# A change to a kernel

A Trainium2 kernel in raw Bass. Each change is traced through the code before it is run; then its result is given, and at the end why.

## The inputs

From the reference program:

~~~python
D_MODEL = 1024
BATCH = 1
SEQ = 256
DEPTH = 2
N_A = DEPTH // 2
N_B = DEPTH - N_A
H_A = 4
DK_A = D_MODEL // H_A
DV_A = 2 * DK_A
WIDTH_A = H_A * DV_A
CHUNK = 128
ROPE_BASE_A = 10000.0
H_B = 16
QK_NOPE = 128
QK_ROPE = 64
V_HEAD = 128
Q_LORA = 768
KV_LORA = 512
WIDTH_B = H_B * V_HEAD
Q_BLOCK = 128
ROPE_BASE_B = 10000.0
IN_A = H_A * DK_A * 2 + WIDTH_A + WIDTH_A
IN_B = Q_LORA + WIDTH_B
DEEPNORM_ALPHA = (2.0 * DEPTH) ** 0.25
DEEPNORM_BETA = (8.0 * DEPTH) ** -0.25
DEPTH_2 = 1
CHUNK_2 = 64
D_RNN = 1024
RNN_BLOCKS = 16
RNN_BLOCK_DIM = D_RNN // RNN_BLOCKS
CONV_WIDTH = 4
LRU_C = 8.0
N_HEADS = 16
N_KV_HEADS = 4
HEAD_DIM = 64
D_ATTN = N_HEADS * HEAD_DIM
D_KV = N_KV_HEADS * HEAD_DIM
IDX_HEADS = 8
IDX_DIM = 64
TOPK_MAX = 256
D_FF = 4 * D_MODEL
N_BRANCHES = 2
EPS = 1e-6
SPLITS = (D_RNN, D_RNN, D_ATTN, D_KV, D_KV, IDX_HEADS * IDX_DIM, IDX_DIM, IDX_HEADS, N_BRANCHES * D_MODEL)
_drawn_inputs = setup_inputs
def setup_inputs(seed=0):
    out = dict(first_inputs(seed))
    for name, value in second_inputs(seed + 1).items():
        if name != "x":
            out[name + "_2"] = value
    return out
def setup_inputs(seed=0):
    import zlib
    import numpy as np
    out = dict(_drawn_inputs(seed))
    spreads = {}
    factors = {'b_q_norm': 8.0,
     'kv_norm': 8.0,
     'norm1_w_2': 3.254,
     'rg_ba_2': 8.0,
     'rg_bx_2': 8.0,
     'q_norm_w_2': 8.0,
     'k_norm_w_2': 8.0,
     'idx_k_norm_w_2': 4.378,
     'gate_b_2': 8.0,
     'norm2_w_2': 3.208}
    for name, (base, spread) in spreads.items():
        noise = np.random.default_rng([zlib.crc32(name.encode()), seed]).standard_normal(out[name].shape)
        drawn = base * np.exp(spread * noise) if base else spread * noise
        out[name] = __import__('jax').numpy.asarray(drawn.astype(out[name].dtype))
    for name, factor in factors.items():
        out[name] = (out[name] * factor).astype(out[name].dtype)
    return out
~~~

## The kernel

This version passes the check below. Parts that the changes do not touch are left out, as marked.

~~~python
import numpy as np
import concourse.bass as bass
from concourse import mybir
F32 = mybir.dt.float32
F32R = mybir.dt.float32r
ACT = mybir.ActivationFunctionType
ALU = mybir.AluOpType
AX = mybir.AxisListType
P = 128
D = 1024
S = 256
NT = S // P
# ... lines 13 to 15 left out
HB, NOPE, ROPE, VH = 16, 128, 64, 128
# ... lines 17 to 25 left out
DFF = 4096
SCALE_C = float(DC) ** -0.5
IDX_SCALE = (float(ID) ** -0.5) * (float(IH) ** -0.5)
NH = HC + HKV + 1
COLUMNS = ("b_q_norm", "kv_norm", "norm1_w_2", "rg_ba_2", "rg_bx_2", "rg_lambda_2", "conv_b_2", "gate_b_2", "norm2_w_2")
COLUMNS_C = (("norm1_w_2", 8), ("norm2_w_2", 8), ("rg_ba_2", 8), ("rg_bx_2", 8), ("rg_lambda_2", 8), ("conv_b_2", 8),
# ... lines 32 to 52 stand in the diff
    "b_squared", "b_qlat", "b_lat", "b_xr", "b_rotated", "b_kr", "b_gate", "b_scored", "b_pmax", "b_masked", "b_pexp", "b_p",
    "b_pturned", "b_pT", "b_valued", "b_og", "b_oT_hi", "b_oT_lo", "b_qn", "b_cos", "b_sin", "b_qr", "b_kn", "b_v",
    "c_sq", "c_total", "c_h0", "c_h1", "c_drain_a", "c_drain_v", "c_kw_hi", "c_kw_lo", "c_sp_in", "c_sp_exp", "c_zeros",
    "c_ikw_mm", "c_ikw", "c_heads", "c_conv0", "c_conv", "small_mm", "small_read", "ix_acc", "selected",
    "rec_ix", "rec_exp", "rec_root", "rec_sum", "rec_u", "rec_scan", "rec_y", "rec_yhi", "rec_ylo", "gelu", "g_tanh",
    "g_mixed", "sc_mm", "sc_in", "sc_max", "sc_exp", "sc_inv", "pt_mm", "pt_in", "val_mm", "c_out",
# ... lines 59 to 73 left out
def landed(u):
    return 16 * (u // RING + (0 if u % RING < FIRST else 1))
# ... lines 76 to 80 left out
        self.T, self.V, self.A, self.G, self.SP = nc.tensor, nc.vector, nc.scalar, nc.gpsimd, nc.sync
# ... lines 82 to 85 left out
        self.ps = nc.alloc_psum_tensor("ps", [P, 8, 512], F32)
# ... lines 87 to 106 left out
    k.tmp = [norms[:, 1 + n, :] for n in range(2)]
    k.ident = k.place("ident", [P, P])
    k.top = (k.top + 63) // 64 * 64
    k.raw = [k.place(f"w_raw{r}", [P, SLOT]) for r in range(RING)]
    k.hi = k.place("w_hi_ring", [P, RING, SLOT], F32R)
    k.lo = k.place("w_lo_ring", [P, RING, SLOT], F32R)
    k.res = k.place("res", [P, NT, D])
    k.xT = [k.place("xT_hi", [P, KD, S], F32R), k.place("xT_lo", [P, KD, S], F32R)]
# ... lines 115 to 174 left out
    k.c_columns, k.vec, at = columns, {}, 0
    for name, n in COLUMNS_C:
        k.vec[name], at = columns[:, at:at + n], at + n
# ... lines 178 to 205 left out
def load(k, u, src):
    if u >= RING:
        wait_lo(k, k.SP, u - RING)
    k.SP.dma_start(k.raw[u % RING][:, 0:src.shape[-1]], src).then_inc(k.s[f"w_landed{u % RING}"], 16)
def sp_program(k):
    d, s = k.d, k.s
    for n in range(2):
        tiles, cols = slice(4 * n, 4 * n + 4), slice(n * SLOT // 2, (n + 1) * SLOT // 2)
# ... lines 214 to 216 left out
        cols = slice(n * SLOT // 2, (n + 1) * SLOT // 2)
        k.SP.dma_start(k.raw[1][:, cols], d["a_w_in"][0, 1][:, cols]).then_inc(s[f"w_first{2 + n}"], 16)
    k.SP.dma_start(k.a_rope[:, :, :], d["k_ropeA"]).then_inc(s["ropeA_in"], 16)
    for h in range(HA):
        for n in range(6):
            if h or n >= FIRST:
                load(k, U_RET + 6 * h + n, d["a_w_in"][h, n])
            if h == 0 and n == 4:
                k.SP.dma_start(k.a_decay[:, :, :], d["k_decay"]).then_inc(s["decay_in"], 16)
                k.SP.dma_start(k.ident[:, :], d["k_ident"]).then_inc(s["ident_in"], 16)
    k.SP.dma_start(k.res[:, :, :], d["x"][0].rearrange("(t p) n -> p t n", p=P)).then_inc(s["res_x"], 16)
# ... lines 228 to 232 left out
    for pair in range(HB // 2):
# ... lines 234 to 255 left out
    for t in range(NT):
        k.SP.wait_ge(s["ff_done"], NT + t + 1)
        k.SP.dma_start(k.out[0, t * P:(t + 1) * P, 512:D], k.res[:, t, 512:D]).then_inc(s["out1"], 16)
# ... lines 259 to 264 left out
def mm3(k, out, lhs, rhs, start, stop):
    (lh, ll), (rh, rl) = lhs, rhs
    k.T.matmul(out, lh, rh, start=start, stop=False, skip_group_check=True)
    k.T.matmul(out, lh, rl, start=False, stop=False, skip_group_check=True)
    return k.T.matmul(out, ll, rh, start=False, stop=stop, skip_group_check=True)
def weights(k, u, nk, cols):
    wait_lo(k, k.T, u)
    return parts(k, u, nk, cols)
def parts(k, u, nk, cols):
    return [z[:, u % RING, 0:nk * cols].rearrange("p (k n) -> p k n", k=nk) for z in (k.hi, k.lo)]
def token_major(k, u, xT, k0, nk, cols, outs, first, last, ready=None):
    wh, wl = weights(k, u, nk, cols)
    for n in range(nk):
        if ready is not None and n % 2 == 0:
            k.T.wait_ge(k.s[ready[0]], ready[1] + (k0 + n) // 2 + 1)
        for t in range(NT):
            x = tuple(z[:, k0 + n, t * P:(t + 1) * P] for z in xT)
            m = mm3(k, outs[t], x, (wh[:, n, :], wl[:, n, :]), first and n == 0, last and n == nk - 1)
    m.then_inc(k.s["w_used"], 1)
def feature_major(k, u, xT, nk, cols, outs, ready=None):
    wh, wl = parts(k, u, nk, cols) if u < FIRST else weights(k, u, nk, cols)
    for part in (range(0, nk // 2), range(nk // 2, nk)):
        for c, out in enumerate(outs):
            for n in part:
                if ready is not None and c == 0 and n % 2 == 0:
                    k.T.wait_ge(k.s[ready[0]], ready[1] + n // 2 + 1)
                if u < FIRST and c == 0 and n % 2 == 0:
                    k.T.wait_ge(k.s["first_lo"], PIECES * u + n // 2 + 1)
                w = tuple(z[:, n, c * P:(c + 1) * P] for z in (wh, wl))
                m = mm3(k, out, w, tuple(z[:, n, :] for z in xT), n == 0 and c % 2 == 0, n == nk - 1)
# ... lines 295 to 321 stand in the diff
    for _ in range(16):
        T.matmul(ps[:, 7, :], k.a_warm[:, 0:P], k.a_warm[:, :], start=True, stop=True, skip_group_check=True)
# ... lines 324 to 330 stand in the diff
    pe_output(k, 1, U_BOUT, k.b_oT, pe_attention_hooks(k))
    pe_hybrid(k)
    pe_feed_forward(k)
def pe_retention(k, h):
    T, s, ps = k.T, k.s, k.ps
# ... lines 336 to 339 left out
    for half in range(2):
        feature_major(k, u + half, k.xT, KD, DKA, halves(ps[:, half, :]), ("x_lo", 0) if h == 0 and half == 0 else None)
# ... lines 342 to 351 left out
    token_major(k, u + 2, k.xT, 0, 4, 512, v_out, True, False)
    if h:
        pe_retention_scores(k, h)
    token_major(k, u + 3, k.xT, 4, 4, 512, v_out, False, True)
# ... lines 356 to 360 left out
    token_major(k, u + 4, k.xT, 0, 4, 512, g_out, True, False)
# ... lines 362 to 367 left out
    token_major(k, u + 5, k.xT, 4, 4, 512, g_out, False, True)
def pe_retention_scores(k, h):
    T, s = k.T, k.s
    T.wait_ge(s["a_rope"], h + 1)
    for e, cols in enumerate((slice(0, 2 * P), slice(2 * P, 3 * P))):
        for n in range(2):
            m = T.matmul(k.ps[:, 0, cols], k.a_qk[:, 2 + n, e * P:(e + 1) * P], k.a_qk[:, n, e * P:2 * P],
                         start=e == 0 and n == 0, stop=n == 1, skip_group_check=True)
    m.then_inc(s["a_scored"], 1)
def pe_turn_head(k, h, banks):
    if h == 0:
        k.T.wait_ge(k.s["ident_in"], 16)
    for n in range(2):
        b = k.ps[:, banks[n], :]
        for c in range(2):
            for t in range(NT):
                m = k.T.transpose(b[:, (2 * c + t) * P:(2 * c + t + 1) * P], k.a_o[:, t, (2 * n + c) * P:(2 * n + c + 1) * P],
                                  k.ident[:, :])
        m.then_inc(k.s["a_oturned"], 1)
def pe_retention_hooks(k):
    T, s = k.T, k.s
    def first():
        T.wait_ge(s["a_oT_lo"], 2 * (HA - 1))
        T.wait_ge(s["a_raw"], 2 * HA)
        T.wait_ge(s["a_sm"], HA)
# ... lines 393 to 400 left out
    return {0: [first], 3: [gates_read], 5: [last_head], 6: [last_split]}
def pe_output(k, layer, u, oT, hooks):
    for n in range(6):
# ... lines 404 to 406 left out
        token_major(k, u + n, oT, 4 * q, 4, 512, [k.ps[:, 2 * b + t, :] for t in range(NT)], q == 0, False)
    for hook in hooks.get(6, ()):
        hook()
    w = [weights(k, u + 6 + b, 4, 512) for b in range(2)]
    for t in range(NT):
        for b in range(2):
            for n in range(4):
                x = tuple(z[:, 12 + n, t * P:(t + 1) * P] for z in oT)
                m = mm3(k, k.ps[:, 2 * b + t, :], x, tuple(z[:, n, :] for z in w[b]), False, n == 3)
# ... lines 416 to 426 stand in the diff
        wh, wl = weights(k, U_DOWN + j, 2, DOWN)
        for n in range(2):
            first, last = j == 0 and n == 0, j == 3 and n == 1
            for t in range(NT):
                x = tuple(z[:, 2 * j + n, t * P:(t + 1) * P] for z in k.xT)
                mm3(k, ps[:, 4 + t, :], x, (wh[:, n, 0:KVL], wl[:, n, 0:KVL]), first, last)
            x = tuple(z[:, 2 * j + n, :] for z in k.xT)
            m = mm3(k, ps[:, 6, 0:S], (wh[:, n, KVL:DOWN], wl[:, n, KVL:DOWN]), x, first, last)
        m.then_inc(s["w_used"], 1)
    T.wait_ge(s["b_qlat"], 1)
    for n in range(3):
        pe_turn_pair(k, "qlat", n, lambda t, c: k.b_qlat[:, t, c * P:(c + 1) * P], ps[:, 1 + n, :])
def pe_scores(k, pair, h):
    T, s, ps, par = k.T, k.s, k.ps, pair % 2
# ... lines 441 to 449 left out
    for q, cols in enumerate((slice(0, P), slice(P, 3 * P))):
        out, qs, keys = ps[:, 5, cols], slice(q * P, (q + 1) * P), slice(0, (q + 1) * P)
        T.matmul(out, k.b_qn[:, par, h, qs], k.b_kn[:, par, h, keys], start=q == 0, stop=False, skip_group_check=True)
        m = T.matmul(out, k.b_qr[:, par, qs], k.b_kr[:, h, keys], start=False, stop=True, skip_group_check=True)
    m.then_inc(s["b_scored"], 1)
def pe_turn_p(k, pair, h):
    T, s, i = k.T, k.s, 2 * pair + h
# ... lines 457 to 459 left out
    for n in range(3):
        m = T.transpose(k.ps[:, 6, n * P:(n + 1) * P], k.b_p[:, h, n * P:(n + 1) * P], k.ident[:, :])
    m.then_inc(s["b_pturned"], 1)
def pe_values(k, pair, h):
    T, s, par, i = k.T, k.s, pair % 2, 2 * pair + h
# ... lines 465 to 467 left out
    out, cols = k.ps[:, 7, h * S:(h + 1) * S], slice(h * VH, (h + 1) * VH)
    T.matmul(out, k.b_v[:, par, 0, cols], k.b_pT[:, h, 0:2 * P], start=h == 0, stop=False, skip_group_check=True)
    T.matmul(out[:, P:2 * P], k.b_v[:, par, 1, cols], k.b_pT[:, h, 2 * P:3 * P], start=False, stop=True,
             skip_group_check=True).then_inc(s["b_valued"], 1)
def pe_pair(k, pair):
    T, s, ps = k.T, k.s, k.ps
# ... lines 474 to 477 left out
    if pair == 0:
# ... lines 479 to 483 left out
        T.wait_ge(s["turned_lo"], TURN["qlat"] + 3)
# ... lines 485 to 487 left out
    for n in range(2):
# ... lines 489 to 495 left out
        m.then_inc(s["w_used"], 1)
# ... lines 497 to 500 left out
    else:
        T.wait_ge(s["turned_lo"], TURN["lat"] + 2)
# ... lines 503 to 513 left out
    m.then_inc(s["w_used"], 1)
# ... lines 515 to 521 left out
    T, s, last = k.T, k.s, HB // 2 - 1
# ... lines 523 to 544 left out
def pe_to_features(k, i, name, t0):
    bank = pe_small_bank(k, i)
# ... lines 547 to 552 left out
def pe_index_scores(k, i, hd):
    bank = pe_small_bank(k, i)
    for q, cols in enumerate(QCOLS):
# ... lines 556 to 558 left out
def pe_recurrence_gates(k, i, n):
    bank = pe_small_bank(k, i)
    k.T.matmul(bank[:, 0:S], k.c_rgw[:, 0, n, :], k.c_xc[:, n, :], start=True, stop=True, skip_group_check=True)
    k.T.matmul(bank[:, S:2 * S], k.c_rgw[:, 1, n, :], k.c_xc[:, n, :], start=False, stop=True,
               skip_group_check=True).then_inc(k.s["small_mm"], 1)
def pe_attention_scores(k, g):
    T, s, ps = k.T, k.s, k.ps
# ... lines 566 to 569 left out
    for r in range(4):
        tile = 4 * (g // 2) + r
        T.matmul(ps[:, 4, r * P:(r + 1) * P], k.c_qT[:, tile, 0:P], k.c_kz[:, g, 0:P], start=r == 0, stop=True,
                 skip_group_check=True)
        m = T.matmul(ps[:, 5 + r // 2, (r % 2) * S:(r % 2 + 1) * S], k.c_qT[:, tile, P:2 * P], k.c_kz[:, g, :],
                     start=r % 2 == 0, stop=True, skip_group_check=True)
    m.then_inc(s["sc_mm"], 1)
def pe_attention_turn(k, g):
    T, s, ps = k.T, k.s, k.ps
# ... lines 579 to 582 left out
    for b, bank in enumerate(TURN_BANKS):
        for c in range(4):
            r, n = divmod(4 * b + c, 3)
            m = T.transpose(ps[:, bank, c * P:(c + 1) * P], k.c_p[:, r, n * P:(n + 1) * P], k.ident[:, :])
        m.then_inc(s["pt_mm"], 1)
def pe_attention_values(k, g):
    T, s, ps = k.T, k.s, k.ps
    T.wait_ge(s["pt_in"], 3 * (g + 1))
    for q in range(NT):
        for r in range(4):
            o = ps[:, 7, (4 * q + r) * DC:(4 * q + r + 1) * DC]
            for n in range(q + 1):
                m = T.matmul(o, k.c_pT[:, r, (q + n) * P:(q + n + 1) * P], k.c_v[:, n, g * DC:(g + 1) * DC],
                             start=q == 0 and r == 0, stop=n == q, skip_group_check=True)
    m.then_inc(s["val_mm"], 1)
QKVI = ((0, 0), (1, 0), (0, 1), (1, 1), (2, 0), (2, 1), (3, 0), (3, 1))
HS_BANKS = ((6, 7), (4, 5))
def pe_index_keys(k):
    T, s = k.T, k.s
    T.wait_ge(s["c_kw_lo"], 1)
    for n in range(KD):
        for t in range(NT):
            x = tuple(z[:, n, t * P:(t + 1) * P] for z in k.xT)
            m = mm3(k, k.ps[:, 4 + t, 0:2 * ID + IH], x, tuple(z[:, n, :] for z in k.c_kw), n == 0, n == KD - 1)
# ... lines 607 to 619 stand in the diff
                    half == 0, half == 1, ("turned_lo", TURN["h"]) if n < 4 else None)
        if b == 3:
            T.wait_ge(s["c_h0"], half + 1)
            T.wait_ge(s["c_h1"], half + 1)
            if half == 1:
                T.wait_ge(s["c_ikw"], 1)
            for c in range(2):
                pe_turn_pair(k, "hs", 2 * half + c, lambda t, c: k.c_h[:, t, c * P:(c + 1) * P], ps[:, HS_BANKS[half][c], :])
    T.wait_ge(s["c_drain_a"], 3)
    T.wait_ge(s["c_drain_v"], 3)
    for n in range(4):
# ... lines 631 to 644 left out
        feature_major(k, U_RNNX + n, k.xT, KD, S, halves(ps[:, n, :]), ("turned_lo", TURN["hs"]) if n == 0 else None)
# ... lines 646 to 682 left out
    for half in range(2):
        T.wait_ge(s["mix_lo"], 2 * half + 2)
# ... lines 685 to 688 left out
    T, s, ps = k.T, k.s, k.ps
# ... lines 690 to 707 left out
def act_hi(k, u):
    if u >= U_END:
        return
    k.A.wait_ge(k.s[f"w_landed{u % RING}"], landed(u))
    if u >= RING:
        k.A.wait_ge(k.s["w_used"], u - RING + 1)
    k.A.activation(k.hi[:, u % RING, :], k.raw[u % RING][:, :], ACT.Copy).then_inc(k.s["w_hi"], 1)
def act_piece(k, u, n):
    if n % 2 == 0:
        k.A.wait_ge(k.s[f"w_first{2 * u + n // 2}"], 16)
    k.A.activation(k.hi[:, u, piece(n)], k.raw[u][:, piece(n)], ACT.Copy).then_inc(k.s["first_hi"], 1)
def act_turned(k, name, pair, bank, hi, weight=None):
    k.A.wait_ge(k.s["turned"], TURN[name] + pair + 1)
    if weight is None:
        k.A.activation(hi[:, 2 * pair:2 * pair + 2, :], bank.rearrange("p (k s) -> p k s", k=2), ACT.Copy).then_inc(
            k.s["turned_hi"], 1)
        return
    for n in range(2):
        tile = 2 * pair + n
        m = k.A.activation(hi[:, tile, :], bank[:, n * S:(n + 1) * S], ACT.Copy, scale=weight[:, tile:tile + 1])
    m.then_inc(k.s["turned_hi"], 1)
def act_root(k, i, tmp):
    k.A.wait_ge(k.s["rs_var"], i + 1)
    k.A.activation(tmp[1], tmp[0], ACT.Sqrt).then_inc(k.s["rs_std"], 1)
def act_dma(k, sem, dst, src):
    k.A.dma_start(dst, src).then_inc(k.s[sem], 16)
def act_program(k):
    A, s, d, ps = k.A, k.s, k.d, k.ps
    for n in range(4):
        tiles = slice(2 * n, 2 * n + 2)
        A.wait_ge(s[f"x_in{n // 2}"], 16)
        A.activation(k.xT[0][:, tiles, :], k.a_xraw[:, tiles, :], ACT.Copy).then_inc(s["x_hi"], 1)
# ... lines 740 to 742 left out
    for u in range(FIRST, AHEAD):
        act_hi(k, u)
# ... lines 745 to 748 left out
    for n in range(6):
        act_hi(k, U_AOUT + n + AHEAD)
        if n == 5:
            act_turned_head(k, HA - 1, (4, 5))
    act_hi(k, U_AOUT + 6 + AHEAD)
    A.wait_ge(s["a_oT_lo"], 2 * HA)
# ... lines 755 to 772 stand in the diff
    A, s, ps = k.A, k.s, k.ps
    u = U_RET + 6 * h
    act_hi(k, u + AHEAD)
    if h:
        act_hi(k, u + 1 + AHEAD)
    A.wait_ge(s["w_used"], u + 2)
    if h:
        A.wait_ge(s["a_rope"], h)
    for n in range(2):
        A.activation(k.a_raw[:, 2 * n:2 * n + 2, :], ps[:, n, :].rearrange("p (k s) -> p k s", k=2), ACT.Copy).then_inc(s["a_raw"], 1)
    if h:
        act_turned_head(k, h - 1, (2, 3))
    else:
        act_hi(k, u + 1 + AHEAD)
    act_hi(k, u + 2 + AHEAD)
    act_hi(k, u + 3 + AHEAD)
    A.wait_ge(s["w_used"], u + 4)
    A.activation(k.a_v[:, 0, :], ps[:, 4, :], ACT.Copy).then_inc(s["a_v0"], 1)
    act_hi(k, u + 4 + AHEAD)
    act_hi(k, u + 5 + AHEAD)
    act_root(k, ROOT["ret"] + h, k.a_tmp)
    A.wait_ge(s["w_used"], u + 6)
    for t in range(NT):
        m = A.activation(k.a_g[:, t, :], ps[:, 2 + t, :], ACT.Silu)
    m.then_inc(s["a_gate"], 1)
def act_turned_head(k, h, banks):
    for n in range(2):
# ... lines 800 to 805 stand in the diff
        act_hi(k, U_QLAT + n + AHEAD)
        if n >= 2:
            b = n - 2
            A.wait_ge(s["w_used"], U_QLAT + n + 1)
            for t in range(NT):
                m = A.activation(k.b_junk[:, 2 * b + t, 0:384], ps[:, 2 * b + t, 0:384], ACT.Square, accum_out=k.b_sq[:, t, b:b + 1])
    m.then_inc(s["b_squared"], 1)
    act_root(k, ROOT["qlat"], k.tmp)
    for n in range(4):
        act_hi(k, U_DOWN + n + AHEAD)
    for n in range(3):
        if n == 0:
            A.wait_ge(s["tablesB_in"], 16 * 5)
        act_turned(k, "qlat", n, ps[:, 1 + n, :], k.b_qlatT[0], k.b_qnorm)
    A.wait_ge(s["w_used"], U_DOWN + 4)
# ... lines 821 to 823 left out
    act_root(k, ROOT["lat"], k.tmp)
def act_exps(k, pair, h):
    A, s, i = k.A, k.s, 2 * pair + h
    A.wait_ge(s["b_pmax"], i + 1)
    for q, cols in enumerate((slice(0, P), slice(P, 3 * P))):
        m = A.activation(k.b_p[:, h, cols], k.b_p[:, h, cols], ACT.Exp, bias=k.b_nmax[:, h, q:q + 1], accum_out=k.b_rsum[:, h, q:q + 1])
    m.then_inc(s["b_pexp"], 1)
def act_pT(k, pair, h):
    A, s, i = k.A, k.s, 2 * pair + h
# ... lines 833 to 835 left out
    A.activation(k.b_pT[:, h, :], k.ps[:, 6, 0:3 * P], ACT.Copy).then_inc(s["b_pT"], 1)
def act_oT(k, pair):
    k.A.wait_ge(k.s["b_og"], pair + 1)
    k.A.activation(k.b_oT[0][:, 2 * pair:2 * pair + 2, :], k.b_og[:, :, :], ACT.Copy).then_inc(k.s["b_oT_hi"], 1)
def act_pair(k, pair):
    A, s, ps, par = k.A, k.s, k.ps, pair % 2
    u = U_PAIR + 4 * pair
    act_hi(k, u + AHEAD)
    A.wait_ge(s["w_used"], u + 1)
# ... lines 845 to 853 left out
    act_hi(k, u + 2 + AHEAD)
    A.wait_ge(s["w_used"], u + 3)
    A.activation(k.b_qn[:, par, :, :], ps[:, 1, :].rearrange("p (h s) -> p h s", h=2), ACT.Copy).then_inc(s["b_qn"], 1)
# ... lines 857 to 859 left out
    act_hi(k, u + 3 + AHEAD)
# ... lines 861 to 863 left out
    A.wait_ge(s["w_used"], u + 4)
    A.activation(k.b_kn[:, par, :, :], ps[:, 3, :].rearrange("p (h s) -> p h s", h=2), ACT.Copy).then_inc(s["b_kn"], 1)
def act_attention_output(k):
    A, s, d, last = k.A, k.s, k.d, HB // 2 - 1
    act_hi(k, U_BOUT + AHEAD)
    act_hi(k, U_BOUT + 1 + AHEAD)
    act_exps(k, last, 0)
    act_hi(k, U_BOUT + 2 + AHEAD)
    act_pT(k, last, 0)
    act_exps(k, last, 1)
    act_hi(k, U_BOUT + 3 + AHEAD)
    act_pT(k, last, 1)
    act_hi(k, U_BOUT + 4 + AHEAD)
    act_oT(k, last)
    act_hi(k, U_BOUT + 5 + AHEAD)
# ... lines 879 to 881 left out
    act_dma(k, "columns_in", k.c_columns[:, :], d["columns"])
    act_dma(k, "kw_in", k.c_kw_raw[:, :, :].rearrange("p k n -> p (k n)"), d["w_ikw"])
    act_dma(k, "rgw_in", k.c_rgw[:, :, :, :].rearrange("p a k n -> p (a k n)"), d["rg_w"])
    act_hi(k, U_BOUT + 6 + AHEAD)
def act_squares(k):
    A, s = k.A, k.s
    for b in range(2):
        cols = slice(b * 512, (b + 1) * 512)
        for t in range(NT):
            A.wait_ge(s[f"ln_t{t}"], 2 + b + 1)
            m = A.activation(k.c_junk[:, t, cols], k.res[:, t, cols], ACT.Square, accum_out=k.c_squares[:, b, t:t + 1])
    m.then_inc(s["c_sq"], 1)
# ... lines 894 to 903 stand in the diff
    for n in range(1, 8):
        act_hi(k, U_QKVI + n + AHEAD)
        if n == 1:
            A.wait_ge(s["c_total"], 1)
            for b in range(2):
                cols = slice(b * 512, (b + 1) * 512)
                A.activation(k.c_h[:, 1, cols], k.res[:, 1, cols], ACT.Copy, scale=k.rs[:, 1:2]).then_inc(s["c_h1"], 1)
        elif n == 6:
            A.wait_ge(s["c_ikw_mm"], 1)
            for t in range(NT):
                m = A.activation(k.c_ikw[:, t, :], ps[:, 4 + t, 0:2 * ID + IH], ACT.Copy, scale=k.rs[:, t:t + 1])
            m.then_inc(s["c_ikw"], 1)
            for c in range(2):
                act_turned(k, "hs", c, ps[:, HS_BANKS[0][c], :], k.xT[0], vec["norm1_w_2"])
        elif n == 7:
            for c in range(2):
                act_turned(k, "hs", 2 + c, ps[:, HS_BANKS[1][c], :], k.xT[0], vec["norm1_w_2"])
        b, half = QKVI[n]
        if half == 0:
            continue
        A.wait_ge(s["w_used"], U_QKVI + n + 1)
        bank, root = ps[:, 2 * (b % 2), :], k.rs[:, 0:1]
        if b < 2:
            m = A.activation(k.c_qk[:, 0, b * 512:(b + 1) * 512], bank, ACT.Copy, scale=root)
        elif b == 2:
            A.activation(k.c_qk[:, 0, D:D + 256], bank[:, 0:256], ACT.Copy, scale=root)
            m = A.activation(k.c_v[:, 0, :], bank[:, 256:512], ACT.Copy, scale=root)
        else:
            m = A.activation(k.c_iq[:, 0, :], bank, ACT.Copy, scale=root)
        m.then_inc(s["c_drain_a"], 1)
        if b == 1:
# ... lines 935 to 940 left out
            A.activation(k.c_kw[0][:, :, :], k.c_kw_raw[:, :, :], ACT.Copy).then_inc(s["c_kw_hi"], 1)
# ... lines 942 to 948 left out
    for n in range(4):
# ... lines 950 to 961 left out
        A.wait_ge(s["w_used"], U_RNNX + n + 1)
        for c in range(2):
            tile = 2 * n + c
            m = A.activation(k.c_xc[:, tile, :], ps[:, n, c * S:(c + 1) * S], ACT.Identity, bias=vec["conv_b_2"][:, tile:tile + 1],
                             scale=vec["conv_w_2"][:, 24 + tile:25 + tile])
        m.then_inc(s["c_conv0"], 1)
    for n in range(16):
# ... lines 969 to 987 left out
        elif n == 9:
            A.wait_ge(s["rec_y"], 1)
            A.activation(k.c_yT[0][:, :, :], k.c_gel[:, :, :], ACT.Copy).then_inc(s["rec_yhi"], 1)
        if n >= 8 and n % 2 == 0:
            act_attention_pT(k, (n - 8) // 2)
        bank = ps[:, n % 2, :]
        if n < 12:
            A.wait_ge(s["w_used"], U_MAIN + n + 1)
        if n < 4:
            A.activation(k.c_gel[:, 2 * n:2 * n + 2, :], bank.rearrange("p (k s) -> p k s", k=2), ACT.Gelu_apprx_tanh).then_inc(s["gelu"], 1)
        elif n < 12:
            half, t0 = (n - 4) // 4, 2 * (n % 4)
# ... lines 1000 to 1007 left out
    A.wait_ge(s["w_used"], U_OATTN)
    for n in range(4):
        act_turned(k, "ya", n, ps[:, 4 + n, :], k.c_yT[0])
    for n in range(4):
        act_hi(k, U_OATTN + n + AHEAD)
        A.wait_ge(s["mix_sum"], n + 1)
        A.activation(k.xT[0][:, 2 * n:2 * n + 2, :], k.c_g0[:, 2 * n:2 * n + 2, :], ACT.Copy, scale=0.5).then_inc(s["mix_hi"], 1)
    for n in range(4):
        act_hi(k, U_WOUT + n + AHEAD)
def act_to_features(k, i, name, t0):
    A, s, hn, bank = k.A, k.s, k.vec["head_norms"], k.ps[:, 4 + i % 4, :]
# ... lines 1019 to 1034 left out
    A, s = k.A, k.s
# ... lines 1036 to 1039 left out
def act_recurrence_gates(k, i, n):
    A, s, bank = k.A, k.s, k.ps[:, 4 + i % 4, :]
    A.wait_ge(s["small_mm"], i + 1)
    A.activation(k.c_rr[:, n, :], bank[:, 0:S], ACT.Sigmoid, bias=k.vec["rg_ba_2"][:, n:n + 1])
    A.activation(k.c_ig[:, n, :], bank[:, S:2 * S], ACT.Sigmoid, bias=k.vec["rg_bx_2"][:, n:n + 1]).then_inc(s["small_read"], 1)
def head_scale(k, g):
    first = 8 * (g // 2) + g % 2
    return k.c_qs[:, :, first:first + 7:2]
def act_attention_exps(k, g):
    A, s = k.A, k.s
# ... lines 1050 to 1052 left out
    for r in range(4):
        for q, cols in enumerate(QCOLS):
            m = A.activation(k.c_p[:, r, cols], k.c_p[:, r, cols], ACT.Exp, bias=k.c_smx[:, q, r:r + 1],
                             scale=head_scale(k, g)[:, q, r:r + 1], accum_out=k.c_ssum[:, q, r:r + 1])
    m.then_inc(s["sc_exp"], 1)
def act_attention_pT(k, g):
    A, s = k.A, k.s
    pT = k.c_pT[:, :, :].rearrange("p r n -> p (r n)")
    for b, bank in enumerate(TURN_BANKS):
# ... lines 1062 to 1064 left out
        A.activation(pT[:, b * 512:(b + 1) * 512], k.ps[:, bank, :], ACT.Copy).then_inc(s["pt_in"], 1)
def act_feed_forward(k):
    A, s, ps = k.A, k.s, k.ps
# ... lines 1068 to 1072 left out
    for n in range(16):
        act_hi(k, U_FFIN + n + AHEAD)
        A.wait_ge(s["w_used"], U_FFIN + n + 1)
# ... lines 1076 to 1079 left out
        A.activation(k.c_fT[0][:, 2 * n:2 * n + 2, :], k.c_fr[:, n % 4, :, :], ACT.Copy).then_inc(s["ff_hi"], 1)
    for n in range(16):
        act_hi(k, U_FFOUT + n + AHEAD)
def dve_lo(k, u):
# ... lines 1084 to 1086 left out
    k.V.tensor_tensor(k.lo[:, u % RING, :], k.raw[u % RING][:, :], k.hi[:, u % RING, :].bitcast(F32), ALU.subtract).then_inc(
        k.s["w_lo"], 1)
def dve_piece(k, u, n):
    k.V.wait_ge(k.s["first_hi"], PIECES * u + n + 1)
    k.V.tensor_tensor(k.lo[:, u, piece(n)], k.raw[u][:, piece(n)], k.hi[:, u, piece(n)].bitcast(F32), ALU.subtract).then_inc(
        k.s["first_lo"], 1)
def dve_turned(k, name, pair, bank, xT, weight=None):
    k.V.wait_ge(k.s["turned_hi"], TURN[name] + pair + 1)
    hi, lo = xT
    if weight is None:
        tiles = slice(2 * pair, 2 * pair + 2)
        k.V.tensor_tensor(lo[:, tiles, :], bank.rearrange("p (k s) -> p k s", k=2), hi[:, tiles, :].bitcast(F32),
                          ALU.subtract).then_inc(k.s["turned_lo"], 1)
        return
    for n in range(2):
        tile = 2 * pair + n
        m = k.V.scalar_tensor_tensor(lo[:, tile, :], bank[:, n * S:(n + 1) * S], weight[:, tile:tile + 1],
                                     hi[:, tile, :].bitcast(F32), ALU.mult, ALU.subtract)
    m.then_inc(k.s["turned_lo"], 1)
def dve_root(k, i, var, out, eps, tmp, scale=1.0, meanwhile=None):
    V, own = k.V, k.v_own
    V.tensor_scalar(tmp[0], var, scale, eps, ALU.mult, ALU.add).then_inc(k.s["rs_var"], 1)
    if meanwhile:
        meanwhile()
    V.wait_ge(k.s["rs_std"], i + 1)
    own.mark(V.reciprocal(out, tmp[1]))
    own.wait()
    own.mark(V.tensor_tensor(tmp[1], out, out, ALU.mult))
    own.wait()
    own.mark(V.tensor_tensor(tmp[1], tmp[1], tmp[0], ALU.mult))
    own.wait()
    own.mark(V.tensor_scalar(tmp[1], tmp[1], -0.5, 1.5, ALU.mult, ALU.add))
    own.wait()
    own.mark(V.tensor_tensor(out, out, tmp[1], ALU.mult))
    own.wait()
def dve_program(k):
    V, s, ps = k.V, k.s, k.ps
    V.memset(k.a_warm[:, :].bitcast(F32), 0.0).then_inc(s["warm_in"], 1)
    for n in range(4):
        tiles = slice(2 * n, 2 * n + 2)
        V.wait_ge(s["x_hi"], n + 1)
        V.tensor_tensor(k.xT[1][:, tiles, :], k.a_xraw[:, tiles, :], k.xT[0][:, tiles, :].bitcast(F32), ALU.subtract).then_inc(s["x_lo"], 1)
# ... lines 1129 to 1133 left out
    for h in range(HA):
        dve_retention(k, h)
    for n in range(6):
        dve_lo(k, U_AOUT + n + AHEAD)
        if n == 5:
# ... lines 1139 to 1145 stand in the diff
    dve_latents(k)
    for pair in range(HB // 2):
# ... lines 1148 to 1154 stand in the diff
    V, s, ps, own = k.V, k.s, k.ps, k.v_own
    u = U_RET + 6 * h
    cos, sin = (k.a_rope[:, n:n + 1, :].broadcast_to([P, 4, S]) for n in range(2))
    qk, tcos, tsin = k.a_qk, k.a_tcos, k.a_tsin
    dve_lo(k, u + AHEAD)
# ... lines 1160 to 1168 left out
    V.tensor_tensor(qk[:, 0::2, :], tcos[:, 0::2, :], tsin[:, 1::2, :], ALU.subtract)
# ... lines 1170 to 1178 left out
    V.wait_ge(s["w_used"], u + 4)
# ... lines 1180 to 1189 left out
    dve_root(k, ROOT["ret"] + h, k.a_mv[:, :, 1], k.a_rs[:, :], 1e-5, k.a_tmp)
    for t in range(NT):
        m = V.tensor_scalar(k.a_o[:, t, :], ps[:, 6 + t, :], k.a_mv[:, t, 0:1], k.a_rs[:, t:t + 1], ALU.subtract, ALU.mult)
    m.then_inc(s["a_o"], 1)
    V.wait_ge(s["a_o"], h + 1)
    V.wait_ge(s["a_gate"], h + 1)
    V.tensor_tensor(k.a_o[:, 1, :], k.a_o[:, 1, :], k.a_g[:, 1, :], ALU.mult).then_inc(s["a_gated1"], 1)
def dve_turned_head(k, h, banks):
    for n in range(2):
        tiles = slice(4 * h + 2 * n, 4 * h + 2 * n + 2)
# ... lines 1200 to 1206 stand in the diff
    def add(t, b):
        r = k.res[:, t, cols[b]]
        if t == 0:
            V.wait_ge(s["o_prod"], 2 * layer + b + 1)
        else:
            V.wait_ge(s["w_used"], u + 7 + b)
# ... lines 1213 to 1215 left out
    def variance(t):
# ... lines 1217 to 1219 left out
        V.tensor_scalar(var[:, t:t + 1], k.mv[:, t, 1:2], 1.0, 1e-5, ALU.mult, ALU.add).then_inc(s["rs_var"], 1)
    def centre(t, b):
        r = k.res[:, t, cols[b]]
        own.mark(V.scalar_tensor_tensor(r, r, k.mv[:, t, 0:1], lnw[:, 0, cols[b]], ALU.subtract, ALU.mult))
    def root(t):
        col = slice(t, t + 1)
        V.wait_ge(s["rs_std"], ROOT[f"ln{layer}"] + t + 1)
# ... lines 1227 to 1229 left out
        own.wait()
        own.mark(V.tensor_scalar(std[:, col], std[:, col], -0.5, 1.5, ALU.mult, ALU.add))
        own.wait()
        own.mark(V.tensor_tensor(rs[:, col], rs[:, col], std[:, col], ALU.mult))
    def scale(t, b):
# ... lines 1235 to 1240 stand in the diff
    V.wait_ge(s[f"lnw{layer}_in"], 32)
    centre(0, 0)
    root(0)
# ... lines 1244 to 1257 stand in the diff
    V, s, ps, own = k.V, k.s, k.ps, k.v_own
    V.wait_ge(s["tablesB_in"], 16 * 5)
    own.mark(V.memset(k.b_kr[:, :, :], 0.0))
    for n in range(4):
        dve_lo(k, U_QLAT + n + AHEAD)
# ... lines 1263 to 1265 left out
    dve_root(k, ROOT["qlat"], k.b_sq2[:, :, 0], k.rs[:, :], 1e-6, k.tmp, 1.0 / QL)
# ... lines 1267 to 1272 left out
    for n in range(3):
        dve_turned(k, "qlat", n, ps[:, 1 + n, :], k.b_qlatT, k.b_qnorm)
    V.wait_ge(s["b_squared"], 2)
    dve_root(k, ROOT["lat"], k.b_sq[:, :, 0], k.rs[:, :], 1e-6, k.tmp, 1.0 / KVL)
# ... lines 1277 to 1281 left out
    V, s, ps, own = k.V, k.s, k.ps, k.v_own
# ... lines 1283 to 1292 left out
    V, s, ps, own, i = k.V, k.s, k.ps, k.v_own, 2 * pair + h
# ... lines 1294 to 1298 left out
    for q, cols in enumerate(qcols):
# ... lines 1300 to 1307 left out
    for q, cols in enumerate(qcols):
# ... lines 1309 to 1311 left out
    V, s = k.V, k.s
# ... lines 1313 to 1317 left out
def dve_pair(k, pair):
    V, s, ps, par = k.V, k.s, k.ps, pair % 2
# ... lines 1320 to 1329 left out
    V.wait_ge(s["w_used"], u + 3)
# ... lines 1331 to 1342 left out
    V.wait_ge(s["w_used"], u + 4)
# ... lines 1344 to 1357 left out
    V, own, s = k.V, k.v_own, k.s
# ... lines 1359 to 1377 left out
def dve_hybrid(k):
    V, s, ps, own, vec = k.V, k.s, k.ps, k.v_own, k.vec
# ... lines 1380 to 1388 left out
    for n in range(1, 8):
        dve_lo(k, U_QKVI + n + AHEAD)
        if n == 1:
            for b in range(2):
                cols = slice(b * 512, (b + 1) * 512)
                V.tensor_scalar(k.c_h[:, 0, cols], k.res[:, 0, cols], k.rs[:, 0:1], None, ALU.mult).then_inc(s["c_h0"], 1)
# ... lines 1395 to 1397 left out
        b, half = QKVI[n]
        if half == 0:
            continue
        V.wait_ge(s["w_used"], U_QKVI + n + 1)
        bank, root = ps[:, 2 * (b % 2) + 1, :], k.rs[:, 1:2]
# ... lines 1403 to 1414 left out
        if b == 1:
# ... lines 1416 to 1418 left out
            V.tensor_tensor(k.c_kw[1][:, :, :], k.c_kw_raw[:, :, :], k.c_kw[0][:, :, :].bitcast(F32), ALU.subtract).then_inc(
                s["c_kw_lo"], 1)
    V.wait_ge(s["c_sq"], 3)
    hs, hr = k.c_hs, k.c_hr
# ... lines 1423 to 1437 left out
    for n in range(16):
        if n >= 9 and n % 2:
            dve_attention_values(k, (n - 9) // 2)
        if n >= 12:
            t = slice(2 * (n - 12), 2 * (n - 12) + 2)
            V.wait_ge(s["w_used"], U_MAIN + n + 1)
# ... lines 1444 to 1478 left out
    for n in range(4):
        dve_lo(k, U_OATTN + n + AHEAD)
        t = slice(2 * n, 2 * n + 2)
        V.wait_ge(s["w_used"], U_OATTN + n + 1)
# ... lines 1483 to 1488 left out
        V.scalar_tensor_tensor(k.xT[1][:, t, :], k.c_g0[:, t, :], 0.5, k.xT[0][:, t, :].bitcast(F32), ALU.mult,
                               ALU.subtract).then_inc(s["mix_lo"], 1)
    for n in range(4):
        dve_lo(k, U_WOUT + n + AHEAD)
        if n >= 2:
            b = n - 2
            V.wait_ge(s["w_used"], U_WOUT + n + 1)
# ... lines 1496 to 1500 left out
    V, own, cw = k.V, k.v_own, k.vec["conv_w_2"]
# ... lines 1502 to 1514 left out
    V, s = k.V, k.s
# ... lines 1516 to 1518 left out
    for q, cols in enumerate(QCOLS):
# ... lines 1520 to 1527 left out
    V, own, isc, wk, m8 = k.V, k.v_own, k.c_isc, k.c_wk, k.c_m8
# ... lines 1529 to 1546 left out
    V, own, isc, wk, m8, eqs, cum, cnt = k.V, k.v_own, k.c_isc, k.c_wk, k.c_m8, k.c_eqs, k.c_cum, k.c_cnt
# ... lines 1548 to 1556 left out
    V, own, wk, eqs, cum, cnt = k.V, k.v_own, k.c_wk, k.c_eqs, k.c_cum, k.c_cnt
# ... lines 1558 to 1568 left out
    V, s, ps, own, isc = k.V, k.s, k.ps, k.v_own, k.c_isc
# ... lines 1570 to 1576 left out
    for half in range(2):
# ... lines 1578 to 1586 left out
    V, s = k.V, k.s
# ... lines 1588 to 1596 left out
def dve_feed_forward(k):
    V, s, ps, own = k.V, k.s, k.ps, k.v_own
# ... lines 1599 to 1610 left out
    for b in range(2):
        for q in range(8):
            dve_lo(k, U_FFOUT + 8 * b + q + AHEAD)
        for t in range(NT):
            if b == 0:
                V.wait_ge(s["w_used"], U_FFOUT + 8)
# ... lines 1617 to 1620 left out
def pool_oT(k, pair):
    tiles = slice(2 * pair, 2 * pair + 2)
    k.G.wait_ge(k.s["b_oT_hi"], pair + 1)
    k.G.tensor_tensor(k.b_oT[1][:, tiles, :], k.b_og[:, :, :], k.b_oT[0][:, tiles, :].bitcast(F32), ALU.subtract).then_inc(
# ... lines 1625 to 1638 left out
    for pair in range(HB // 2):
# ... lines 1640 to 1652 left out
def pool_hybrid(k):
# ... lines 1654 to 1667 left out
    G.tensor_tensor(k.c_yT[1][:, :, :], k.c_gel[:, :, :], k.c_yT[0][:, :, :].bitcast(F32), ALU.subtract).then_inc(s["rec_ylo"], 1)
    for n in range(16):
        G.wait_ge(s["ff_hi"], n + 1)
        G.tensor_tensor(k.c_fT[1][:, 2 * n:2 * n + 2, :], k.c_fr[:, n % 4, :, :], k.c_fT[0][:, 2 * n:2 * n + 2, :].bitcast(F32),
                        ALU.subtract).then_inc(s["ff_lo"], 1)
    for t in range(NT):
        G.wait_ge(s["ff_done"], t + 1)
        G.dma_start(k.out[0, t * P:(t + 1) * P, 0:512], k.res[:, t, 0:512]).then_inc(s["out0"], 16)
# ... lines 1676 to 1730 left out
        for half in range(2):
# ... lines 1732 to 1738 left out
    return np.arange(S, dtype=f)[None, :] * inv[:, None]
def constants():
# ... lines 1741 to 1751 left out
    for r in range(P):
        half = ROPE // 2
# ... lines 1754 to 1772 left out
~~~

## The check

Each version is built for the chip and then run in the instruction-level simulator with its race detector on. The run must end, and the outputs must be finite and agree with the reference within bounds. A version can fail by a data race, a semaphore race, a deadlock, NaN or inf, wrong values, a read of memory that it has not written, or a refusal by the build. The simulator fills memory that was never written with NaN and refuses most reads of bytes that still belong to an earlier tile.

## Change 1, to the kernel above

~~~diff
--- before.py
+++ after.py
@@ -32,21 +32,21 @@
              ("conv_w_2", 32), ("gate_b_2", 16), ("head_norms", 3))
 RING = 4
 SLOT = 2048
-WARM = 12
+WARM = 5
 AHEAD = 3
 FIRST = 2
 PIECES = 4
 RL = 5
 U_RET, U_AOUT, U_QLAT, U_DOWN, U_PAIR, U_BOUT = 0, 24, 32, 36, 40, 72
 U_QKVI, U_RNNX, U_MAIN, U_OATTN, U_WOUT, U_FFIN, U_FFOUT, U_END = 80, 88, 92, 108, 112, 116, 132, 148
-TURN = {"a": 0, "qlat": 4, "lat": 7, "h": 9, "hs": 13, "ya": 17, "res": 21}
+TURN = {"a": -2, "qlat": 2, "lat": 5, "h": 5, "hs": 9, "ya": 13, "res": 17}
 ROOT = {"ret": 0, "ln0": 4, "qlat": 6, "lat": 7, "ln1": 8, "rms": 10, "heads": 11}
 SEMAPHORES = (
     *(f"w_landed{r}" for r in range(RING)), "w_hi", "w_lo", "w_used",
     "x_in0", "x_in1", *(f"w_first{n}" for n in range(2 * FIRST)), "first_hi", "first_lo", "x_hi", "x_lo", "warm_in", "res_x", "ident_in", "ropeA_in", "decay_in", "lnw0_in", "lnw1_in", "tablesB_in", "columns_in", "kw_in",
     "rgw_in", "out0", "out1",
     "v_own", "a_own", "g_own",
-    "turned", "turned_hi", "turned_lo", "rs_var", "rs_std",
+    "turned", "turned_hi", "turned_lo", "norm_turned", "norm_hi", "norm_lo", "rs_var", "rs_std",
     "a_raw", "a_sin", "a_rope", "a_scored", "a_sm", "a_v0", "a_v1", "a_inner", "a_o", "a_gate", "a_gated0", "a_gated1",
     "a_oturned", "a_oT_hi", "a_oT_lo",
     "o_prod", "ln_t0", "ln_t1",
@@ -295,27 +295,43 @@
     m.then_inc(k.s["w_used"], 1)
 def halves(*banks):
     return [b[:, n * S:(n + 1) * S] for b in banks for n in range(2)]
-def keep_warm(k, products):
-    for _ in range(products):
-        k.T.matmul(k.ps[:, 7, :], k.xT[0][:, 0, 0:P], k.xT[0][:, 0:2, :].rearrange("p k s -> p (k s)"),
-                   start=True, stop=True, skip_group_check=True)
+def keep_warm(k, u):
+    for _ in range(WARM):
+        k.T.matmul(k.ps[:, 7, :], k.hi[:, u % RING, 0:P], k.hi[:, u % RING, 0:512], start=True, stop=True, skip_group_check=True)
 def pe_turn_pair(k, name, pair, src, bank):
     for n in range(2):
         for t in range(NT):
             m = k.T.transpose(bank[:, (2 * n + t) * P:(2 * n + t + 1) * P], src(t, 2 * pair + n), k.ident[:, :])
     m.then_inc(k.s["turned"], 1)
-def pe_turn_normed(k, layer, b):
+def pe_turn_first(k, layer, t):
+    k.T.wait_ge(k.s[f"ln_t{t}"], 2 * layer + 1)
+    for tile in range(4):
+        m = k.T.transpose(first_tiles(k, t)[:, tile, :], k.res[:, t, tile * P:(tile + 1) * P], k.ident[:, :])
+    m.then_inc(k.s["norm_turned"], 1)
+def first_tiles(k, t):
+    return k.ps[:, 4:6, :].rearrange("p b (n t s) -> p (b n) t s", n=2, t=NT)[:, :, t, :]
+def pe_turn_second(k, layer):
     for t in range(NT):
-        k.T.wait_ge(k.s[f"ln_t{t}"], 2 * layer + b + 1)
-        for pair in (2 * b, 2 * b + 1):
-            for n in range(2):
-                tile = 2 * pair + n
-                m = k.T.transpose(k.ps[:, 4 + pair, (2 * n + t) * P:(2 * n + t + 1) * P], k.res[:, t, tile * P:(tile + 1) * P],
-                                  k.ident[:, :])
-            if t == NT - 1:
-                m.then_inc(k.s["turned"], 1)
-        if b == 0 and t == 0:
-            keep_warm(k, WARM)
+        k.T.wait_ge(k.s[f"ln_t{t}"], 2 * layer + 2)
+    for pair in (2, 3):
+        pe_turn_pair(k, "", pair, lambda t, c: k.res[:, t, c * P:(c + 1) * P], k.ps[:, 4 + pair, :])
+def pe_first_units(k, layer, u, cols):
+    T, s = k.T, k.s
+    pe_turn_first(k, layer, 0)
+    w = [weights(k, u + b, 4, cols) for b in range(2)]
+    keep_warm(k, u)
+    for t in range(NT):
+        T.wait_ge(s["norm_lo"], 2 * layer + t + 1)
+        for b in range(2):
+            for n in range(4):
+                if (t, b, n) == (0, 1, 2):
+                    pe_turn_first(k, layer, 1)
+                x = tuple(z[:, n, t * P:(t + 1) * P] for z in k.xT)
+                m = mm3(k, k.ps[:, 2 * b + t, 0:cols], x, tuple(z[:, n, :] for z in w[b]), n == 0, False)
+            if t == 1:
+                m.then_inc(s["w_used"], 1)
+                if b == 0:
+                    pe_turn_second(k, layer)
 def pe_program(k):
     T, s, ps = k.T, k.s, k.ps
     T.wait_ge(s["warm_in"], 1)
@@ -324,7 +340,7 @@
     for h in range(HA):
         pe_retention(k, h)
     pe_output(k, 0, U_AOUT, k.a_oT, pe_retention_hooks(k))
-    pe_turn_normed(k, 0, 0)
+    pe_first_units(k, 0, U_QLAT, 384)
     pe_latents(k)
     for pair in range(HB // 2):
         pe_pair(k, pair)
@@ -416,11 +432,8 @@
             m.then_inc(k.s["o_prod"] if t == 0 else k.s["w_used"], 1)
 def pe_latents(k):
     T, s, ps = k.T, k.s, k.ps
-    for n in range(4):
-        half, b = n // 2, n % 2
-        if n == 1:
-            pe_turn_normed(k, 0, 1)
-        token_major(k, U_QLAT + n, k.xT, 4 * half, 4, 384, [ps[:, 2 * b + t, 0:384] for t in range(NT)], half == 0, half == 1,
+    for b in range(2):
+        token_major(k, U_QLAT + 2 + b, k.xT, 4, 4, 384, [ps[:, 2 * b + t, 0:384] for t in range(NT)], False, True,
                     ("turned_lo", TURN["a"]))
     T.wait_ge(s["turned_lo"], TURN["a"] + 4)
     for j in range(4):
@@ -607,13 +620,13 @@
     m.then_inc(s["c_ikw_mm"], 1)
 def pe_hybrid(k):
     T, s, ps = k.T, k.s, k.ps
-    pe_turn_normed(k, 1, 0)
+    pe_first_units(k, 1, U_QKVI, 512)
     for n, (b, half) in enumerate(QKVI):
+        if n < 2:
+            continue
         if b >= 2 and half == 0:
             T.wait_ge(s["c_drain_a"], b - 1)
             T.wait_ge(s["c_drain_v"], b - 1)
-        if n == 1:
-            pe_turn_normed(k, 1, 1)
         if n == 6:
             pe_index_keys(k)
         token_major(k, U_QKVI + n, k.xT, 4 * half, 4, 512, [ps[:, 2 * (b % 2) + t, :] for t in range(NT)],
@@ -755,18 +768,16 @@
     A.wait_ge(s["a_o"], HA)
     for name, dst in (("k_ropeB", k.b_rope), ("k_rotB", k.b_rot), ("k_maskB", k.b_mask), ("b_q_norm", k.b_qnorm), ("kv_norm", k.b_kvnorm)):
         act_dma(k, "tablesB_in", dst[tuple(slice(None) for _ in dst.shape)], d[name])
-    for t in range(NT):
-        act_root(k, ROOT["ln0"] + t, [z[:, t:t + 1] for z in k.tmp])
-    for n in range(4):
-        if n == 2:
-            act_hi(k, U_QLAT + AHEAD - 1)
+    act_layer_norm(k, 0)
+    act_hi(k, U_QLAT + AHEAD - 1)
+    for n in (2, 3):
         act_turned(k, "a", n, ps[:, 4 + n, :], k.xT[0])
     act_latents(k)
     for pair in range(HB // 2):
         act_pair(k, pair)
     act_attention_output(k)
-    for t in range(NT):
-        act_root(k, ROOT["ln1"] + t, [z[:, t:t + 1] for z in k.tmp])
+    A.wait_ge(s["columns_in"], 16)
+    act_layer_norm(k, 1, k.vec["norm1_w_2"])
     act_hybrid(k)
     act_feed_forward(k)
 def act_retention(k, h):
@@ -800,6 +811,18 @@
         k.A.wait_ge(k.s["a_oturned"], 2 * h + n + 1)
         k.A.activation(k.a_oT[0][:, 4 * h + 2 * n:4 * h + 2 * n + 2, :], k.ps[:, banks[n], :].rearrange("p (k s) -> p k s", k=2),
                        ACT.Copy).then_inc(k.s["a_oT_hi"], 1)
+def act_layer_norm(k, layer, weight=None):
+    A, s = k.A, k.s
+    for t in range(NT):
+        act_root(k, ROOT[f"ln{layer}"] + t, [z[:, t:t + 1] for z in k.tmp])
+        A.wait_ge(s["norm_turned"], 2 * layer + t + 1)
+        hi, bank = k.xT[0][:, 0:4, t * P:(t + 1) * P], first_tiles(k, t)
+        if weight is None:
+            m = A.activation(hi, bank, ACT.Copy)
+        else:
+            for n in range(4):
+                m = A.activation(hi[:, n, :], bank[:, n, :], ACT.Copy, scale=weight[:, n:n + 1])
+        m.then_inc(s["norm_hi"], 1)
 def act_latents(k):
     A, s, ps = k.A, k.s, k.ps
     for n in range(4):
@@ -894,10 +917,8 @@
     act_root(k, ROOT["rms"], k.tmp)
 def act_hybrid(k):
     A, s, ps, vec = k.A, k.s, k.ps, k.vec
-    A.wait_ge(s["columns_in"], 16)
-    for n in range(4):
-        if n == 2:
-            act_hi(k, U_QKVI + AHEAD - 1)
+    act_hi(k, U_QKVI + AHEAD - 1)
+    for n in (2, 3):
         act_turned(k, "h", n, ps[:, 4 + n, :], k.xT[0], vec["norm1_w_2"])
     act_hi(k, U_QKVI + AHEAD)
     act_squares(k)
@@ -1139,7 +1160,7 @@
             dve_turned_head(k, HA - 1, (4, 5))
     dve_lo(k, U_AOUT + 6 + AHEAD)
     V.wait_ge(s["res_x"], 16)
-    dve_layer_norm(k, 0, U_AOUT, lambda n: dve_turned(k, "a", n, ps[:, 4 + n, :], k.xT))
+    dve_layer_norm(k, 0, U_AOUT)
     dve_lo(k, U_QLAT + AHEAD - 1)
     for n in (2, 3):
         dve_turned(k, "a", n, ps[:, 4 + n, :], k.xT)
@@ -1148,7 +1169,7 @@
         dve_pair(k, pair)
     dve_attention_output(k)
     V.wait_ge(s["columns_in"], 16)
-    dve_layer_norm(k, 1, U_BOUT, lambda n: dve_turned(k, "h", n, ps[:, 4 + n, :], k.xT, k.vec["norm1_w_2"]))
+    dve_layer_norm(k, 1, U_BOUT, k.vec["norm1_w_2"])
     dve_hybrid(k)
     dve_feed_forward(k)
 def dve_retention(k, h):
@@ -1200,7 +1221,7 @@
         k.V.wait_ge(k.s["a_oT_hi"], 2 * h + n + 1)
         k.V.tensor_tensor(k.a_oT[1][:, tiles, :], k.ps[:, banks[n], :].rearrange("p (k s) -> p k s", k=2),
                           k.a_oT[0][:, tiles, :].bitcast(F32), ALU.subtract).then_inc(k.s["a_oT_lo"], 1)
-def dve_layer_norm(k, layer, u, turned):
+def dve_layer_norm(k, layer, u, weight=None):
     V, s, own, lnw = k.V, k.s, k.v_own, k.lnw[layer]
     var, std, rs = k.tmp[0], k.tmp[1], k.rs
     cols = [slice(b * 512, (b + 1) * 512) for b in range(2)]
@@ -1235,6 +1256,16 @@
         r = k.res[:, t, cols[b]]
         own.wait()
         V.scalar_tensor_tensor(r, r, rs[:, t:t + 1], lnw[:, 1, cols[b]], ALU.mult, ALU.add).then_inc(s[f"ln_t{t}"], 1)
+    def first(t):
+        V.wait_ge(s["norm_hi"], 2 * layer + t + 1)
+        (hi, lo), bank = (z[:, 0:4, t * P:(t + 1) * P] for z in k.xT), first_tiles(k, t)
+        if weight is None:
+            m = V.tensor_tensor(lo, bank, hi.bitcast(F32), ALU.subtract)
+        else:
+            for n in range(4):
+                m = V.scalar_tensor_tensor(lo[:, n, :], bank[:, n, :], weight[:, n:n + 1], hi[:, n, :].bitcast(F32), ALU.mult,
+                                           ALU.subtract)
+        m.then_inc(s["norm_lo"], 1)
     add(0, 0)
     add(0, 1)
     variance(0)
@@ -1244,14 +1275,14 @@
     add(1, 0)
     scale(0, 0)
     add(1, 1)
+    first(0)
     variance(1)
     centre(1, 0)
     root(1)
     scale(1, 0)
     centre(0, 1)
-    turned(0)
-    turned(1)
     centre(1, 1)
+    first(1)
     scale(0, 1)
     scale(1, 1)
 def dve_latents(k):
~~~

### Trace

**Step 1. Hunks in order.**
- Constants: WARM goes from 12 to 5. The `TURN` bases become a −2, qlat 2, lat 5, h 5, hs 9, ya 13, res 17. Semaphores `norm_turned`, `norm_hi`, `norm_lo` are added.
- PE helpers: `keep_warm` reads the `hi` ring and writes bank 7. `pe_turn_first` transposes res tiles 0..3 of one token tile into banks 4 and 5. `pe_turn_second` fills banks 6 and 7. `pe_first_units` runs units u and u+1 into banks 0..3.
- `pe_program`, `pe_latents`, `pe_hybrid`: they call the new function and drop units 32, 33, 80, 81 from the old loops.
- ACT: `act_layer_norm` writes xT hi tiles 0..3 per token tile. Pairs 2 and 3 still use `act_turned`. The `columns_in` wait moves earlier.
- DVE: `dve_layer_norm` takes a weight. `first(t)` writes xT lo, and `turned(0)`, `turned(1)` are gone.

**Step 2. Does the view match the transposes?** `ps[:, 4:6, :]` is [128, 2, 512], with 512 = n·256 + t·128 + s. Bank stride 512 equals two n strides of 256, so (b n) merges. Tile 3, t=1 lies in bank 5, columns 384..511. The writer and both readers use `first_tiles`, and the xT target `[:, 0:4, t*P:(t+1)*P]` is also [128, 4, 128]. The unweighted ACT read spans two banks; the Trainium skill's advanced details page allows one instruction to read several PSUM banks. The DVE operations have one PSUM and one SBUF tensor input, and write SBUF. All four tiles start at partition 0. The generator unpacks into hi and lo, since `k.xT` has two entries.

**Step 3. Can the new waits form a cycle?** Layer 0 is run by hand.
- DVE: add(0,0), add(0,1), variance(0) raises `rs_var`. ACT's root 0 answers with `rs_std`. DVE continues through root(0), add(1,0) and scale(0,0), so `ln_t0` = 1, then add(1,1), then `first(0)` waiting `norm_hi` ≥ 1.
- add(1,b) needs `w_used` 31 and 32, which come from `pe_output`, already past on PE.
- PE: `pe_turn_first(0)` waits `ln_t0` ≥ 1, then `norm_turned` = 1. ACT gives `norm_hi` = 1, DVE gives `norm_lo` = 1.
- DVE then does variance(1), centre(1,0), root(1), for which ACT is free, and scale(1,0): `ln_t1` = 1. PE at (0,0,2) passes, `norm_turned` = 2, ACT `norm_hi` = 2.
- DVE does centre(0,1), centre(1,1), `first(1)` giving `norm_lo` = 2, then both second scales give 2 and 2. `pe_turn_second` waits for exactly those.

No party waits on something behind itself. In layer 1 the waits are `ln_t` 3 and 4, `norm_*` 3 and 4; each equals 2·layer+t+1 or the matching `ln_t` count.

**Step 4. Are the weights for both first units ready before these waits?** `weights` needs w_lo for 32 and 33. ACT's `act_hi(k, U_AOUT + 6 + AHEAD)` and DVE's `dve_lo(k, U_AOUT + 6 + AHEAD)` are both unit 33 and precede the norm. Unit 34 comes after the norm on both engines; PE needs it only in `pe_latents`. Slot reuse for 34 needs `w_used` ≥ 31, met by `pe_output`. In layer 1, ACT makes hi of 81 in `act_attention_output`. The matching dve_lo lies in left-out lines of `dve_attention_output`; the point rests on those and nothing printed contradicts it.

**Step 5. w_used counts.** `pe_first_units` increments at t=1, b=0 and at t=1, b=1, giving 33 and 34. Both token tiles of a unit are done by its increment. `pe_latents` adds units 34 and 35, making 36; unit index plus one holds throughout. In the hybrid, n=0 and 1 are skipped and carried no drain wait, since that needs b ≥ 2, so no wait is lost.

**Step 6. TURN.** Pair 2 of "a": −2+2+1 = 1, pair 3: 2. `token_major` with k0=4 waits −2+2+1 = 1 at n=0 and 2 at n=2. The full wait is −2+4 = 2. qlat uses 3..5, lat 6..7, h pairs 2 and 3 use 8 and 9, and hs begins at 10. In the hybrid, units n=2 and 3 wait 5+2+1 = 8, then 9. The bases agree.

**Step 7. Do PE writes to banks 4 and 5 for t=1 meet readers of t=0?** The PSUM page counts different columns of one bank as a collision. `pe_turn_first(1)` issues after `T.wait_ge(s["norm_lo"], 2 * layer + 1)`. DVE's increment follows its own reads, and it waited for `norm_hi`, so ACT's reads are finished too. On one and the same token tile ACT and DVE do not overlap there, because `first(t)` waits `norm_hi`. The next writer of banks 4 and 5 (down projection, index keys) follows `norm_lo` 2 or 4.

**Step 8. Banks 0..3 against the residual adds.** t=0 products enter banks 0 and 2 after `norm_lo` 1, past add(0,0) and add(0,1). Could add(1,1), reading bank 3, still be running? PE writes 1 and 3 only after the second `norm_lo`, which DVE raises after variance(1), root(1) and their own waits. That is ordered.

**Step 9. Accumulation.** Each bank 2b+t gets start at n=0 of its first unit only, and units 2 and 3 pass `first` False, so they add to set bits. The interleaved transposes clear bits in banks 4..7 only. `keep_warm` writes bank 7 before `pe_turn_second` overwrites it through the same PE queue. The earlier readers of bank 7 (a_o at layer 0, b_og at layer 1) lie behind the attention results that fed `pe_output`.

**Step 10. keep_warm's operands.** `k.hi[:, u % RING, 0:512]` is slot 0 for 32 and for 80, written in full by `act_hi` and covered by the w_lo waits just before. It cannot be overwritten before `w_used` 33 or 81. It no longer touches xT, so ACT's xT hi write has no PE reader beside it. An unseen caller of `keep_warm` or `pe_turn_normed` cannot be excluded, but none is printed.

**Step 11. SBUF overlaps.** PE reads xT tiles 0..3, columns 0..127, while ACT and DVE write columns 128..255: disjoint bytes. `act_turned` then writes tiles 4..7. PE transposes res[:, t, 0:512] while DVE centres 512:1024: disjoint as well. scale(0,1) has its `own.wait()` after both centre marks. `norm1_w_2` is read by ACT after `A.wait_ge(s["columns_in"], 16)`, now ahead of the norm; its DMA was issued earlier on the same queue.

**Step 12. Weighing.** No fault was found. The riskiest new access is the t=1 transpose into banks 4 and 5, which still held t=0's tiles; `T.wait_ge(s["norm_lo"], 2 * layer + t + 1)` closes it. What remains uncertain is left-out code, chiefly dve_lo of unit 81. The forecast is a pass.

Verdict before the run: it passes the check (chance of passing: 86 in 100).

### Result

The version passed the check. It also gave the right result on a Trainium2 chip.

## Why change 1 passed

A near version failed with a data race:

~~~text
RaceCondition: Single-core race (core 0)
WRITE(xT_hi_60) without proper synchronization with prior op READ(xT_hi_60) which is PE instruction #1045, but this WRITE is only synchronized with PE instructions through #1040.
Prior Instruction I-1595 :  PE Matmult out=[dt.float32@ps_set+3584:[[4096, 128], [1, 512]]] in=[dt.float32r@xT_hi_60_set:[[2048, 128], [1, 512]], dt.float32r@xT_hi_60_set:[[2048, 128], [1, 128]]] start_tensor_calc=True stop_tensor_calc=True tile_size=(128, 128) tile_position=(0, 0) 
[cut]
~~~

From that version to this one:

~~~diff
--- before.py
+++ after.py
@@ -296,8 +296,7 @@
 def halves(*banks):
     return [b[:, n * S:(n + 1) * S] for b in banks for n in range(2)]
-def keep_warm(k, products):
-    for _ in range(products):
-        k.T.matmul(k.ps[:, 7, :], k.xT[0][:, 0, 0:P], k.xT[0][:, 0:2, :].rearrange("p k s -> p (k s)"),
-                   start=True, stop=True, skip_group_check=True)
+def keep_warm(k, u):
+    for _ in range(WARM):
+        k.T.matmul(k.ps[:, 7, :], k.hi[:, u % RING, 0:P], k.hi[:, u % RING, 0:512], start=True, stop=True, skip_group_check=True)
 def pe_turn_pair(k, name, pair, src, bank):
     for n in range(2):
@@ -320,6 +319,6 @@
     T, s = k.T, k.s
     pe_turn_first(k, layer, 0)
-    keep_warm(k, WARM)
     w = [weights(k, u + b, 4, cols) for b in range(2)]
+    keep_warm(k, u)
     for t in range(NT):
         T.wait_ge(s["norm_lo"], 2 * layer + t + 1)
~~~

The weak spot is the gap between PE's first `norm_turned` increment and ACT's write of `k.xT[0][:, 0:4, t * P:(t + 1) * P]`. Of PE's progress there, ACT awaits only `norm_turned`, so for the first token tile it knows nothing of PE work issued after the transposes.

In the near version `keep_warm(k, WARM)` followed `pe_turn_first(k, layer, 0)` and read `k.xT[0][:, 0, 0:P]` and `k.xT[0][:, 0:2, :]`. The message shows this matmul: output at ps+3584, which is 7·512 and so bank 7, with a 512-column and a 128-column input from `xT_hi_60`. The write is covered through PE #1040 and the read is #1045. The gap of 5 equals `WARM`, so #1040 is likely the transpose that carries the increment. The message does not name the writer; it is likely ACT's copy.

In this version the products read `k.hi[:, u % RING, 0:P]` and `k.hi[:, u % RING, 0:512]`. `keep_warm(k, u)` stands after `weights(...)`, so that slot is filled. Its next writer, unit u+4, waits in `act_hi` for `w_used` ≥ u+1, which PE raises only after these products.

The rule is the checker's, from the message: a write must be synchronized with every earlier read of the same bytes by another engine. The code supplies the waits.

The trace in hindsight. The forecast was right. Step 10 decided it: it saw that the warm products no longer touch xT, so "ACT's xT hi write has no PE reader beside it", and that slot 0 is held until `w_used` 33 or 81. Recounted: 32 % 4 = 80 % 4 = 0, and units 36 and 84 wait for 33 and 81.



Step 4 rested on left-out lines for the low part of unit 81, and step 10 left open an unseen caller of the old helpers; the pass settles both for the simulator. Step 9's release of bank 7 at layer 1 also leaned on readers that are left out. The chip run gave the right result.

To carry over. When filler matmuls follow the instruction that signals another engine, check that the operands they read are not what that engine then writes. Move their reads to a buffer whose fill is already awaited and whose reuse waits for a later increment of the same engine.
